# A change to a kernel

A Trainium2 kernel in Tile. Each change is traced through the code before it is run; then its result is given, and at the end why.

## The inputs

From the reference program:

~~~python
D_MODEL = 2048
BATCH = 1
SEQ = 256
DEPTH = 1
POOL_WIDTH = D_MODEL // 2
POOL_WINDOWS = (2, 4, 8, 16)
N_POOL_GROUPS = len(POOL_WINDOWS)
POOL_GROUP = POOL_WIDTH // N_POOL_GROUPS
N_Q_HEADS = 16
N_KV_HEADS = 4
GROUP = N_Q_HEADS // N_KV_HEADS
HEAD_DIM = D_MODEL // N_Q_HEADS
NSA_WIDTH = N_Q_HEADS * HEAD_DIM
KV_WIDTH = N_KV_HEADS * HEAD_DIM
CMP_BLOCK = 32
CMP_STRIDE = 16
CMP_HIDDEN = 2 * HEAD_DIM
SEL_BLOCK = 64
N_SEL = 16
WINDOW = 512
Q_BLOCK = 128
ROPE_THETA = 10000.0
EPS = 1e-6
NEG = -1e30
FORCE = 1e6
N_BRANCHES = 2
IN_SPLITS = (POOL_WIDTH, POOL_WIDTH, NSA_WIDTH, KV_WIDTH, KV_WIDTH, KV_WIDTH, KV_WIDTH,
             KV_WIDTH, KV_WIDTH, NSA_WIDTH, 3 * N_Q_HEADS)
D_IN = sum(IN_SPLITS)
HEAD_DIM_2 = 128
N_HEADS_A = D_MODEL // 256
N_KV_A = max(1, N_HEADS_A // 4)
N_HEADS_B = D_MODEL // 256
GRID_W = 64
NA_ROWS = 8
NA_COLS = 16
ROPE_AXIS_DIM = HEAD_DIM_2 // 2
D_FF = -(-(8 * D_MODEL) // (3 * 256)) * 256
NORM_EPS = 1e-6
def setup_inputs(seed=0):
    out = dict(first_inputs(seed))
    for name, value in second_inputs(seed + 1).items():
        if name != "x":
            out[name + "_2"] = value
    return out
def setup_inputs(seed=0):
    import zlib
    import numpy as np
    out = dict(_drawn_inputs(seed))
    spreads = {}
    factors = {'cmp_pe_k': 8.0,
     'cmp_w1_k': 3.286,
     'cmp_w2_k': 3.148,
     'cmp_pe_v': 7.384,
     'b_merge': 8.0,
     'b_ada_2': 3.214,
     'norm1_w_2': 8.0,
     'q_norm_w_2': 8.0,
     'k_norm_w_2': 8.0,
     'nat_rpb_2': 8.0,
     'norm2_w_2': 3.652}
    for name, (base, spread) in spreads.items():
        noise = np.random.default_rng([zlib.crc32(name.encode()), seed]).standard_normal(out[name].shape)
        drawn = base * np.exp(spread * noise) if base else spread * noise
        out[name] = __import__('jax').numpy.asarray(drawn.astype(out[name].dtype))
    for name, factor in factors.items():
        out[name] = (out[name] * factor).astype(out[name].dtype)
    return out
~~~

## The kernel

This version passes the check below. Parts that the changes do not touch are left out, as marked.

~~~python
from collections import deque
from contextlib import ExitStack
import numpy as np
import concourse.bass as bass
import concourse.tile as tile
from concourse import mybir
from concourse._compat import with_exitstack
F32 = mybir.dt.float32
F32R = mybir.dt.float32r
AF = mybir.ActivationFunctionType
ALU = mybir.AluOpType
AX = mybir.AxisListType
PSUM = bass.MemoryType.PSUM
D = 2048
S = 256
KD = D // 128
# ... lines 17 to 19 left out
SCALE = 128.0 ** -0.5
# ... lines 21 to 34 left out
HI_BUFS = 4
LOOK = HI_BUFS - 1
ST_BUFS = 3
class Job:
    def __init__(self, src, units, width=2048, kind="w"):
        self.src = src
        self.units = units
        self.width = width
        self.kind = kind
        self.before = None
        self.st = None
@with_exitstack
def two_block_kernel(ctx: ExitStack, tc: tile.TileContext, A, out: bass.AP):
    nc = tc.nc
    const = ctx.enter_context(tc.tile_pool(name="const", bufs=1))
    arena = ctx.enter_context(tc.tile_pool(name="arena", bufs=1))
    wts = ctx.enter_context(tc.tile_pool(name="wts", bufs=1))
    work = ctx.enter_context(tc.tile_pool(name="work", bufs=1))
    psum = ctx.enter_context(tc.tile_pool(name="psum", bufs=1, space=PSUM))
    ctx.enter_context(tc.manual_schedule())
    V, ACT, PE, SP = nc.vector, nc.scalar, nc.tensor, nc.sync
    def big(name, dtype=F32, shape=(128, KD, S)):
        return arena.tile(list(shape), dtype, tag="L16", name=name, bufs=7)
    def quarter(name):
        return arena.tile([128, 4, S], F32, tag="S4", name=name, bufs=4)
    def t1(name="t1"):
        return work.tile([128, S], F32, tag="t1", name=name, bufs=5)
    def sml(w, name="sml"):
        return work.tile([128, w], F32, tag="sml", name=name, bufs=16, padded_shape=[128, 16])
    def p_mm(name="mm"):
        return psum.tile([128, 512], F32, tag="mm", name=name, bufs=3)
    def p_sc(name="sc"):
        return psum.tile([128, 512], F32, tag="sc", name=name, bufs=2)
    def p_tp(name="tp"):
        return psum.tile([128, 512], F32, tag="tp", name=name, bufs=2)
    def p_pv(name="pv"):
        return psum.tile([128, 512], F32, tag="pv", name=name, bufs=1)
    def tt(o, a, b, op):
        V.tensor_tensor(o, a, b, op)
    def mul(o, a, b):
        V.tensor_tensor(o, a, b, ALU.mult)
    def add(o, a, b):
        V.tensor_tensor(o, a, b, ALU.add)
# ... lines 78 to 82 left out
    xt = big("xt")
    ACT.dma_start(cols, A["cols"])
    for qd in range(4):
        SP.dma_start(xt[:, 4 * qd:4 * qd + 4], A["xT"][:, 4 * qd:4 * qd + 4])
    ACT.dma_start(tabs, A["tabs"])
    def col(name, i=0, n=1):
        o, _ = COLS[name]
        return cols[:, o + i:o + i + n]
    def tab(name):
        o, w = TABS[name]
        return tabs[:, o:o + w]
    ident = tab("ident")
    ones = const.tile([128, 128], F32, name="ones")
    V.memset(ones, 1.0)
    eps = const.tile([128, 1], F32, name="eps")
    V.memset(eps, EPS)
    mod = const.tile([128, 96], F32, name="mod")
# ... lines 100 to 114 stand in the diff
            if it is not None:
                it[age]()
                if age == len(it) - 1:
                    pipe[age] = None
        while pipe and pipe[-1] is None:
            pipe.pop()
    def drain():
        while bg or items or any(x is not None for x in pipe):
            tick()
    def ws(src, K, order, rhs, post, N=S):
        tiles = [(n, k) for n in order for k in range(K)]
        st = {}
        def unit(part):
            def f(hi, lo):
                for j, (n, k) in enumerate(part):
                    if k == 0:
                        st[n] = p_mm()
                    ps = st[n][:, :N]
                    xh, xl = rhs(n, k)
                    wh, wl = hi[:, j * 128:(j + 1) * 128], lo[:, j * 128:(j + 1) * 128]
                    PE.matmul(ps, wh, xh, start=(k == 0), stop=False)
                    PE.matmul(ps, wh, xl, start=False, stop=False)
                    PE.matmul(ps, wl, xh, start=False, stop=(k == K - 1))
                    if k == K - 1:
                        post(n, st.pop(n)[:, :N])
            return f
        jobs = []
        assert len(tiles) % 16 == 0
        for i in range(0, len(tiles), 16):
            jobs.append(Job(src[i // 16], [unit(tiles[i:i + 8]), unit(tiles[i + 8:i + 16])]))
        return jobs
    def astat(src, N, lhs, post, K=KD, width=2048):
        kc = width // N
        st = {}
        def unit(ks):
            def f(hi, lo):
                for j, k in enumerate(ks):
                    if k == 0:
                        st[0], st[1] = p_mm(), p_mm()
                    xh, xl = lhs(k)
                    wh, wl = hi[:, j * N:(j + 1) * N], lo[:, j * N:(j + 1) * N]
                    for t in range(2):
                        sl = slice(t * 128, (t + 1) * 128)
                        ps = st[t][:, :N]
                        PE.matmul(ps, xh[:, sl], wh, start=(k == 0), stop=False)
                        PE.matmul(ps, xl[:, sl], wh, start=False, stop=False)
                        PE.matmul(ps, xh[:, sl], wl, start=False, stop=(k == K - 1))
                    if k == K - 1:
                        for t in range(2):
                            post(t, st.pop(t)[:, :N])
            return f
        jobs = []
        for i in range(0, K, kc):
            ks = list(range(i, i + kc))
            jobs.append(Job(src[i // kc], [unit(ks[:kc // 2]), unit(ks[kc // 2:])], width=width))
        return jobs
    ada_jobs = deque()
    ada_acc = {}
    def ada_reduce(p):
# ... lines 174 to 185 stand in the diff
            src = A["ada"][_k * 256:(_k + 1) * 256, _p * 1024:(_p + 1) * 1024]
            j = Job(src.rearrange("(a p) n -> p a n", p=128), None, kind="ada")
            j.p, j.k = _p, _k
            ada_jobs.append(j)
    def load(j):
        j.st = wts.tile([128, 2048], F32, tag="stage", name="stage", bufs=ST_BUFS)
        dst = j.st[:, :j.width]
# ... lines 193 to 195 left out
    def split(j, half):
        if j.kind == "ada":
            if j.k == 0:
                ada_reduce(j.p - 1)()
                ada_acc[j.p] = work.tile([128, 1024], F32, tag="ada", name="ada", bufs=1)
            acc = ada_acc[j.p]
            for a in range(2):
                w = j.st[:, a * 1024:(a + 1) * 1024]
                k = 2 * j.k + a
                if k == 0:
                    V.tensor_scalar(acc, w, cact[:, 0:1], None, op0=ALU.mult)
# ... lines 207 to 213 stand in the diff
        lo = wts.tile([128, 1024], F32R, tag="lo", name="lo", bufs=HI_BUFS)[:, :h]
        src = j.st[:, half * h:(half + 1) * h]
        split_to(hi, lo, src)
        return hi, lo
    class Stream:
        def __init__(self):
            self.jobs = []
            self.units = []
# ... lines 222 to 224 left out
            self.hl = {}
        def add(self, jobs):
            for j in jobs:
                i = len(self.jobs)
                self.jobs.append(j)
                if j.kind == "ada":
                    self.units.append((i, 0, True))
                else:
                    self.units += [(i, 0, False), (i, 1, True)]
        def start_loads(self):
            while self.n_load < min(ST_BUFS, len(self.jobs)):
                load(self.jobs[self.n_load])
                self.n_load += 1
        def split_one(self):
            if self.n_split >= len(self.units):
                return
            i, half, last = self.units[self.n_split]
            j = self.jobs[i]
            self.hl[self.n_split] = split(j, half)
            self.n_split += 1
            if last and self.n_load < len(self.jobs):
                nj = self.jobs[self.n_load]
                load(nj)
                self.n_load += 1
        def weight_units(self, a, b):
            return sum(1 for u in range(a, b) if self.jobs[self.units[u][0]].kind == "w")
        def step(self):
            u = self.n_mm
            i, half, last = self.units[u]
            j = self.jobs[i]
            while self.n_split < len(self.units) and self.weight_units(u, self.n_split) < HI_BUFS:
                self.split_one()
            hl = self.hl.pop(u)
            self.n_mm += 1
            if j.kind == "ada":
                return
            if half == 0 and j.before is not None:
                j.before()
            j.units[half](*hl)
            if last:
                tick()
        def run(self, upto=None):
            end = len(self.units) if upto is None else upto
            while self.n_mm < end:
                self.step()
    stream = Stream()
    def rope(ps, dst, cos, sin):
        a, b = t1("rs"), t1("rc")
        mul(a[0:64], ps[64:128], sin[64:128])
        mul(a[64:128], ps[0:64], sin[0:64])
        mul(b, ps, cos)
        add(dst, a, b)
    def sums(acc, m):
        ps = p_pv("sums")
        for j in range(m):
            for t in range(2):
                PE.matmul(ps[:, 2 * j + t:2 * j + t + 1], acc[:, j, t * 128:(t + 1) * 128],
                          ones[:, 0:1], start=True, stop=True)
        return ps
    def rstd_of(src, n):
        r = sml(n, "rstd")
        ACT.activation(r, src, AF.Sqrt, bias=eps, scale=1.0 / D)
        V.reciprocal(r, r)
        return r
    def spread(rcol, name):
        dg = t1("dg")
        for t in range(2):
            V.tensor_scalar(dg[:, t * 128:(t + 1) * 128], ident, rcol[:, t:t + 1], None, op0=ALU.mult)
        ps = p_pv("spread")
        PE.matmul(ps[:, :S], ones, dg, start=True, stop=True)
# ... lines 295 to 304 stand in the diff
    W2 = pool_a[:, 2720:2720 + 544].rearrange("p (n t) -> p n t", n=2)
    pooled = big("pooled", F32R, (128, 2, 8, S))
    graw = big("graw", F32, (128, 8, S))
    nc.gpsimd.memset(pool_a, 0.0)
    def post_up(n, ps):
        mul(U[:, n, 16:], ps, R["bc"])
        if n % 2 == 1:
            g = n // 2
            cur, w = U[:, n - 1:n + 1], 1
            for nxt in (W1, W2, W1, W2)[:g + 1]:
                add(nxt[:, :, 16:], cur[:, :, 16:], cur[:, :, 16 - w:272 - w])
# ... lines 316 to 334 left out
    gm = {}
# ... lines 336 to 338 left out
        ACT.activation(b, a, AF.Sigmoid, bias=col("b_merge", n))
        gm[n] = b
    def post_po(n, ps):
        mul(R["part"][:, n], ps, gm.pop(n))
    def alloc_kv():
        kv = big("kv", F32, (128, 4, 1024))
        R["ks"] = kv[:, 0].rearrange("p (h t) -> p h t", h=4)
        R["kw"] = kv[:, 1].rearrange("p (h t) -> p h t", h=4)
        R["vs"] = kv[:, 2].rearrange("p (t n) -> p t n", t=2)
        R["vw"] = kv[:, 3].rearrange("p (t n) -> p t n", t=2)
        R["kraw"] = quarter("kraw")
        R["vraw"] = quarter("vraw")
        R["w2c"] = quarter("w2c")[:, 0:2].rearrange("p a (b e) -> p (a b) e", e=128)
        SP.dma_start(R["w2c"], A["w2c"])
# ... lines 353 to 358 stand in the diff
                add(kbf[:, a * 16:(a + 1) * 16, h, :],
                    rv[:, h, a:a + 15, :].rearrange("p n b -> p b n"),
# ... lines 361 to 367 stand in the diff
            if n == 3:
                R["kbk"] = kb_build(R["kraw"], col("pe_k", 0, 32))
        elif n < 8:
            mul(R["vraw"][:, n - 4], ps, R["bc"])
        elif n < 12:
            rope(ps, R["ks"][:, n - 8], tab("cos"), tab("sin"))
        else:
            rope(ps, R["kw"][:, n - 12], tab("cos"), tab("sin"))
    def post_v(dst):
        def f(t, ps):
# ... lines 378 to 386 stand in the diff
    vrep = const.tile([128, 4, 128], F32, name="vrep")
    def cmp_jobs(src, c, key):
        st = {}
        def unit(ls):
# ... lines 391 to 413 stand in the diff
            PE.matmul(ps[:, :64], R["w2c"][:, f2], hdn[:, 0, f2].rearrange("p h n -> p (h n)"),
                      start=(f2 == 0), stop=(f2 == 1))
        p4 = ps[:, :64].rearrange("p (h n) -> p h n", h=4)
        a, b = t1("kca"), t1("kcb")
        a4, b4 = (x[:, :64].rearrange("p (h n) -> p h n", h=4) for x in (a, b))
        cs = col("cosc", 0, 16)[:, None, :].to_broadcast([128, 4, 16])
        sn = col("sinc", 0, 16)[:, None, :].to_broadcast([128, 4, 16])
        mul(a4[0:64], p4[64:128], sn[64:128])
        mul(a4[64:128], p4[0:64], sn[0:64])
        mul(b4, p4, cs)
        add(kcT, a4, b4)
    def cmp_v():
        hrep = quarter("hrep").rearrange("p (f g) (r c) -> p f (g r) c", f=2, c=128)
        for f2 in range(2):
# ... lines 428 to 430 left out
        ps = p_pv("vc")
# ... lines 432 to 450 left out
    def push_group(g):
        pc = {}
        def c_s():
# ... lines 454 to 468 left out
        def c_n():
            e = pc["e"]
            s = sml(8, "smc")
            V.tensor_reduce(s, e, axis=AX.X, op=ALU.add)
            V.reciprocal(s, s)
            mul(s.rearrange("p (t h) -> p t h", t=2), s.rearrange("p (t h) -> p t h", t=2),
                gates[:, :, g * 4:g * 4 + 4, 0])
            mul(e, e, s[:, :, None].to_broadcast([128, 8, 16]))
            m1 = col("cm01", 0, 32).rearrange("p (t n) -> p t n", t=2)
            for t in range(2):
                mul(e[:, t * 4:t * 4 + 4], e[:, t * 4:t * 4 + 4],
                    m1[:, t][:, None, :].to_broadcast([128, 4, 16]))
        def c_t():
            tp = p_tp("tpc")
# ... lines 483 to 492 stand in the diff
        st = {}
        def s():
            sc = p_sc().rearrange("p (b k) -> p b k", b=2)
            q = qT[g][:, hh, t * 128:(t + 1) * 128]
            for b, kk in enumerate(("ks", "kw")):
                PE.matmul(sc[:, b, :n], q, R[kk][:, g, :n], start=True, stop=True)
            sm = work.tile([128, 2, S], F32, tag="sm", name="sm", bufs=2)
            add(sm[:, :, :n], sc[:, :, :n],
                tab("causal")[:, S - n:][:, None, :].to_broadcast([128, 2, n]))
            mx = sml(2, "mx")
            V.tensor_reduce(mx, sm[:, :, :n], axis=AX.X, op=ALU.max)
            V.tensor_scalar(mx, mx, -SCALE, None, op0=ALU.mult)
# ... lines 505 to 509 left out
        def nrm():
            sm, ss = st["sm"], st["ss"]
            V.reciprocal(ss, ss)
            mul(ss, ss, gates[:, t, h, 1:3])
            for b in range(2):
                ACT.activation(sm[:, b, :n], sm[:, b, :n], AF.Copy, scale=ss[:, b:b + 1])
        def tr():
            tp = p_tp().rearrange("p (b k) -> p b k", b=4)
            nb = 2 * (t + 1)
            for b in range(2):
                for kt in range(t + 1):
                    PE.transpose(tp[:, b * (t + 1) + kt], st["sm"][:, b, kt * 128:(kt + 1) * 128], ident)
# ... lines 522 to 532 stand in the diff
                              start=False, stop=(b == 1 and kt == t))
            of = t1("of")[:, :128]
            sl = slice(t * 128, (t + 1) * 128)
            mul(of, o, sg[g][:, hh, sl])
            if "o_hi" not in R:
                R["o_hi"], R["o_lo"] = big("o_hi", F32R), big("o_lo", F32R)
            split_to(R["o_hi"][:, h, sl], R["o_lo"][:, h, sl], of)
        return [s, nrm, tr, pv]
    def post_m1(n, ps):
        if n == 0:
            R["gm1"] = big("gm1")
        mul(R["gm1"][:, n], ps, R["bc"])
# ... lines 545 to 547 left out
        b = work.tile([128, S], F32, tag="gm", name="gm", bufs=3)
# ... lines 549 to 552 left out
    def load_xres():
# ... lines 554 to 556 left out
        R["acc"] = work.tile([128, 2, S], F32, tag="pT", name="acc", bufs=1)
    def sq_acc(n, x, scaled):
        acc = R["acc"]
        dst = acc if n == 0 else work.tile([128, 2, S], F32, tag="sm", name="sq", bufs=2)
# ... lines 561 to 569 left out
    up_gp = ws(A["wp"], KD, range(8), rhs_h, post_up) + ws(A["wp"][8:], KD, range(8), rhs_h, post_gp)
# ... lines 571 to 573 left out
    mix = ws(A["wmix"], 2, range(8), rhs_mix, post_mix)
    mix[0].before = alloc_y
    def rhs_y(n, k):
        return R["y"][:, 0, k], R["y"][:, 1, k]
    m0 = ws(A["wm0"], KD, range(16), rhs_h, post_m0)
    po = ws(A["wpo"], 8, range(16), rhs_y, post_po)
    mpo = []
    for i in range(8):
        mpo += [m0[2 * i], m0[2 * i + 1], po[i]]
# ... lines 583 to 596 stand in the diff
    for g in range(1, 4):
        qgm += qg[8 * g:8 * g + 8] + m1[2 * g - 2:2 * g]
    qgm += m1[6:]
    def rhs_o(n, k):
        return R["o_hi"][:, k], R["o_lo"][:, k]
    def rhs_m(n, k):
        return R["m_hi"][:, k], R["m_lo"][:, k]
    no = ws(A["wno"], KD, range(16), rhs_o, post_no)
    no[0].before = drain
    wo = ws(A["wo"], KD, range(16), rhs_m, post_wo)
    wo[0].before = load_xres
    def mixed(jobs, every, n_max):
        res, n = [], 0
        for i, j in enumerate(jobs):
            res.append(j)
            if (i + 1) % every == 0 and n < n_max and ada_jobs:
                res.append(ada_jobs.popleft())
                n += 1
# ... lines 615 to 712 stand in the diff
        kr = work.tile([128, S], F32, tag="gm", name="kr", bufs=3)
        rope(ps, kr, R["cos2k"], R["sin2k"])
        def f():
            p = p_pv("kms")
            PE.matmul(p[:, :S], ones, sqk, start=True, stop=True)
# ... lines 718 to 769 stand in the diff
            mx, ss = sml(2, "mx"), sml(2, "ss")
            if which == "a":
                V.tensor_reduce(mx, sc, axis=AX.X, op=ALU.max)
                mul(mx, mx, nscq[:, h])
# ... lines 774 to 780 stand in the diff
                src = sm
            for t in range(2):
                ACT.activation(sm[:, t], src[:, t], AF.Exp, bias=mx[:, t:t + 1],
                               scale=scq[:, h, t:t + 1] if which == "a" else 1.0,
                               accum_out=ss[:, t:t + 1])
            st["sm"], st["ss"] = sm, ss
        def nrm():
            V.reciprocal(st["ss"], st["ss"])
            for t in range(2):
                ACT.activation(st["sm"][:, t], st["sm"][:, t], AF.Copy, scale=st["ss"][:, t:t + 1])
        def tr():
            tp = p_tp().rearrange("p (k q) -> p k q", k=2)
            for kt in range(2):
                for t in range(2):
                    PE.transpose(tp[:, kt, t * 128:(t + 1) * 128],
                                 st["sm"][:, t, kt * 128:(kt + 1) * 128], ident)
            pT = work.tile([128, 2, S], F32, tag="pT", name="pT", bufs=1)
            ACT.activation(pT, tp, AF.Copy)
            st["pT"] = pT
# ... lines 800 to 807 stand in the diff
            dst = R["oa"] if which == "a" else R["ob"]
            split_to(dst[:, 0, h], dst[:, 1, h], o)
        return [s, nrm, tr, pv]
    def post_gate(n, ps):
        b = work.tile([128, S], F32, tag="gm", name="gm", bufs=3)
        ACT.activation(b, ps, AF.Sigmoid)
        gm[n] = b
    def post_oa(n, ps):
        if n == 0:
            R["part"] = big("part2")
        mul(R["part"][:, n], ps, gm.pop(n))
# ... lines 819 to 825 left out
    def post_wo2(n, ps):
        if n == 0:
            R["acc"] = work.tile([128, 2, S], F32, tag="pT", name="acc", bufs=1)
# ... lines 829 to 831 left out
        def f(n, k):
            return R[key][:, 0, k], R[key][:, 1, k]
# ... lines 834 to 836 left out
    qaj = ws(A["wqa"], KD, range(8), rhs_h, post_qa)
    vbj = astat(A["wvb"], 512, lhs_h, post_vb(0)) + astat(A["wvb"][4:], 512, lhs_h, post_vb(1))
    kqj = ws(A["wkqb"], KD, range(16), rhs_h, post_kqb)
    gaj = ws(A["wga"], KD, range(16), rhs_h, post_gate)
    oaj = ws(A["woa"], 8, range(16), rhs_of("oa"), post_oa)
    gbj2 = ws(A["wgb2"], KD, range(16), rhs_h, post_gate)
    obj = ws(A["wob"], 8, range(16), rhs_of("ob"), post_ob)
    wo2 = ws(A["wo2"], KD, range(16), rhs_m, post_wo2)
    jl = kaj + vaj + qaj + vbj + kqj
    for i in range(8):
        jl += [gaj[2 * i], gaj[2 * i + 1], oaj[i]]
    obj[0].before = drain
# ... lines 849 to 868 stand in the diff
        def post_gu(n, ps):
            f, r = divmod(n, 2)
            i = f - n0
            if r == 0:
                if i == 0:
                    hid[p] = (big("f_hi", F32R), big("f_lo", F32R))
                sgt[f] = work.tile([128, S], F32, tag="gm", name="sgt", bufs=3)
                ACT.activation(sgt[f], ps, AF.Silu)
            else:
                b = sgt.pop(f)
                mul(b, ps, b)
                split_to(hid[p][0][:, i], hid[p][1][:, i], b)
        def post_dn(n, ps):
            V.scalar_tensor_tensor(R["x"][:, n], ps, modc(5, n), R["x"][:, n], op0=ALU.mult, op1=ALU.add)
            if p == 2:
                if n == 0:
                    R["acc"] = work.tile([128, 2, S], F32, tag="pT", name="acc", bufs=1)
                sq_acc(n, R["x"][:, n], False)
        def rhs_f(n, k):
            return hid[p][0][:, k], hid[p][1][:, k]
        return (ws(A["wgu"][2 * n0:], KD, range(2 * n0, 2 * (n0 + cnt)), rhs_h, post_gu),
                ws(A["wd"][n0:], cnt, range(16), rhs_f, post_dn))
    fj = []
# ... lines 892 to 902 stand in the diff
    rb = spread(r1, "bc")
    fin = big("fin")
    for k in range(KD):
        V.scalar_tensor_tensor(fin[:, k], R["x"][:, k], col("fin2", k), rb, op0=ALU.mult, op1=ALU.mult)
        if k % 4 == 3:
            SP.dma_start(out[:, k - 3:k + 1], fin[:, k - 3:k + 1])
def _tiles(w, order=None):
    k, n = w.shape[0] // 128, w.shape[1] // 128
    t = w.reshape(k, 128, n, 128).transpose(2, 0, 1, 3)
    if order is not None:
        t = t[order]
    t = t.reshape(n * k // 16, 16, 128, 128).transpose(0, 2, 1, 3)
    return np.ascontiguousarray(t).reshape(n * k // 16, 128, 2048)
def _rows(w, n):
    k = w.shape[0] // 128
    kc = 2048 // n
# ... lines 919 to 923 left out
def _arrays(I):
# ... lines 925 to 975 left out
    rr, cidx = t // 64, t % 64
    cs = np.clip(cidx - 8, 0, 48)
    ok = (cidx[None] >= cs[:, None]) & (cidx[None] < cs[:, None] + 16)
    ir = rr[None] - rr[:, None] + 7
    ic = np.clip(cidx[None] - cidx[:, None] + 15, 0, 30)
    b = np.where(ok[None], a["nat_rpb_2"][0][:, ir, ic], f(NEG))
    r["bias"] = np.ascontiguousarray(b.reshape(8, 2, 128, S).transpose(0, 2, 1, 3))
    w = a["w_in"][0]
    o = np.cumsum([0, 1024, 1024, 2048, 512, 512, 512, 512, 512, 512, 2048, 48])
    u_p, g_p, q, kc, vc, ks, vs, kw, vw, gn, gb = [w[:, o[i]:o[i + 1]] for i in range(11)]
    r["wp"] = _tiles(np.concatenate([u_p, g_p], 1))
    mx = a["pool_mix"][0].reshape(4, 2, 128, 2, 128).transpose(2, 0, 3, 1, 4)
    r["wmix"] = np.ascontiguousarray(mx).reshape(1, 128, 2048)
    r["wm0"] = _tiles(a["w_merge"][0][:, :D])
    r["wm1"] = _tiles(a["w_merge"][0][:, D:])
# ... lines 991 to 997 stand in the diff
    qg = np.stack([q.reshape(D, 4, 512), gn.reshape(D, 4, 512)], 2).reshape(D, 4096)
    r["wqg"] = _tiles(qg)
    r["wno"] = _tiles(a["w_nsa_out"][0])
    r["wo"] = _tiles(a["w_out"][0])
    r["ada"] = a["w_ada_2"][0]
    w = a["w_in_2"][0]
    o = np.cumsum([0, 1024, 256, 256, 1024, 1024, 1024, 2048, 2048])
    qa, ka, va, qb, kb, vb, ga, gb = [w[:, o[i]:o[i + 1]] for i in range(8)]
    def halves(m):
        return m.reshape(D, -1, 128)[:, :, perm].reshape(D, -1)
    r["wka"] = _tiles(halves(ka))
    r["wva"] = _rows(va, 256)
# ... lines 1010 to 1022 left out
def kernel(**inputs):
# ... lines 1024 to 1027 left out
    A = {k: nc.dram_tensor(f"in_{k}", v.shape, mybir.dt.from_np(v.dtype), kind="ExternalInput").ap()
# ... lines 1029 to 1035 left out
~~~

## The check

Each version is built for the chip and then run in the instruction-level simulator with its race detector on. The run must end, and the outputs must be finite and agree with the reference within bounds. A version can fail by a data race, a semaphore race, a deadlock, NaN or inf, wrong values, a read of memory that it has not written, or a refusal by the build. The simulator fills memory that was never written with NaN and refuses most reads of bytes that still belong to an earlier tile. Tile gives a tile its slot at its first write; tiles of one tag take their slots in the order in which the code first writes them, while other ready work may be reordered; a deadlock over slots is found when the kernel is built.

## Change 1, to the kernel above

~~~diff
--- before.py
+++ after.py
@@ -100,15 +100,23 @@
     cact = const.tile([128, 16], F32, name="cact")
     def modc(j, k=None):
         return mod[:, j * 16:(j + 1) * 16] if k is None else mod[:, j * 16 + k:j * 16 + k + 1]
-    bg = deque()
+    bg = []
     pipe = []
     items = deque()
+    clock = [0]
+    def later(fn, wait=1):
+        bg.append((clock[0] + wait, fn))
+    def push_item(stages, wait=2):
+        items.append((clock[0] + wait, stages))
     def tick():
-        if bg:
-            bg.popleft()()
+        clock[0] += 1
+        due = [e for e in bg if e[0] <= clock[0]]
+        for e in due:
+            bg.remove(e)
+            e[1]()
         if not items and not any(x is not None for x in pipe):
             return
-        new = items.popleft() if items else None
+        new = items.popleft()[1] if items and items[0][0] <= clock[0] else None
         pipe.insert(0, new)
         for age in range(len(pipe) - 1, -1, -1):
             it = pipe[age]
@@ -174,12 +182,16 @@
         def f():
             if p not in ada_acc:
                 return
-            ps = p_pv("adap")
-            for i in range(8):
-                PE.matmul(ps[:, i:i + 1], ada_acc[p][:, i * 128:(i + 1) * 128], ones[:, 0:1],
-                          start=True, stop=True)
-            del ada_acc[p]
-            add(mod[:, p * 8:(p + 1) * 8], ps[:, :8], col("b_ada", p * 8, 8))
+            acc = ada_acc.pop(p)
+            for q in range(2):
+                tp = p_tp("adat").rearrange("p (b k) -> p b k", b=4)
+                for i in range(4):
+                    c = (4 * q + i) * 128
+                    PE.transpose(tp[:, i], acc[:, c:c + 128], ident)
+                sm = sml(4, "adas")
+                V.tensor_reduce(sm, tp, axis=AX.X, op=ALU.add)
+                c = p * 8 + q * 4
+                add(mod[:, c:c + 4], sm, col("b_ada", c, 4))
         return f
     for _p in range(12):
         for _k in range(8):
@@ -207,7 +219,7 @@
                 else:
                     V.scalar_tensor_tensor(acc, w, cact[:, k:k + 1], acc, op0=ALU.mult, op1=ALU.add)
             if j.k == 7:
-                bg.append(ada_reduce(j.p))
+                later(ada_reduce(j.p), 3)
             return None
         h = j.width // 2
         hi = wts.tile([128, 1024], F32R, tag="hi", name="hi", bufs=HI_BUFS)[:, :h]
@@ -295,10 +307,10 @@
         bc = work.tile([128, S], F32, tag=name, name=name, bufs=3 if name == "gm" else 1)
         ACT.activation(bc, ps[:, :S], AF.Copy)
         return bc
-    h_hi, h_lo = big("h_hi", F32R), big("h_lo", F32R)
+    R = {}
+    h_hi, h_lo = R["h"] = big("h_hi", F32R), big("h_lo", F32R)
     def rhs_h(n, k):
-        return h_hi[:, k], h_lo[:, k]
-    R = {}
+        return R["h"][0][:, k], R["h"][1][:, k]
     pool_a = big("pool_a", F32, (128, 4096))
     U = pool_a[:, 0:8 * 272].rearrange("p (n t) -> p n t", n=8)
     W1 = pool_a[:, 2176:2176 + 544].rearrange("p (n t) -> p n t", n=2)
@@ -353,6 +365,7 @@
     def kb_build(raw, pe):
         kbf = big("kbf", F32, (128, 4096))[:, :1920].rearrange("p (l h n) -> p l h n", l=32, h=4)
         kb = big("kb", F32R, (128, 2, 2048))
+        nc.gpsimd.memset(kb[:, :, 1920:].bitcast(F32), 0.0)
         rv = raw.rearrange("p h (n b) -> p h n b", b=16)
         for h in range(4):
             for a in range(2):
@@ -361,7 +374,7 @@
                     pe[:, a * 16:(a + 1) * 16, None].to_broadcast([128, 16, 15]))
         fl = kbf.rearrange("p l h n -> p (l h n)")
         split_to(kb[:, 0, :1920], kb[:, 1, :1920], fl)
-        return kb[:, :, :1920].rearrange("p c (l x) -> p c l x", l=32)
+        return kb
     def post_kv(n, ps):
         if n < 4:
             mul(R["kraw"][:, n], ps, R["bc"])
@@ -378,9 +391,16 @@
             ACT.activation(R[dst][:, t], ps, AF.Copy, scale=R["rcol"][:, t:t + 1])
         return f
     gates = const.tile([128, 2, 16, 3], F32, name="gates")
-    def post_gb(t, ps):
-        ACT.activation(gates[:, t], ps.rearrange("p (h c) -> p h c", c=3), AF.Sigmoid,
-                       scale=R["rcol"][:, t:t + 1])
+    def post_gb(n, ps):
+        gt = t1("gt")
+        ACT.activation(gt, ps, AF.Copy)
+        def f():
+            tp = p_tp("gtt").rearrange("p (b k) -> p b k", b=4)
+            for t in range(2):
+                PE.transpose(tp[:, t], gt[:, t * 128:(t + 1) * 128], ident)
+                ACT.activation(gates[:, t], tp[:, t, :48].rearrange("p (h c) -> p h c", c=3),
+                               AF.Sigmoid, scale=R["rcol"][:, t:t + 1])
+        later(f, 1)
     hdn = const.tile([128, 2, 2, 4, 16], F32, name="hdn")
     nc.gpsimd.memset(hdn, 0.0)
     kcT = const.tile([128, 4, 16], F32, name="kcT")
@@ -391,23 +411,28 @@
             def f(hi, lo):
                 kb = R[key]
                 for j, l in enumerate(ls):
-                    for f2 in range(2):
-                        if l == 0:
-                            st[f2] = p_mm()
-                        ps = st[f2][:, :60]
-                        sl = slice(j * 256 + f2 * 128, j * 256 + f2 * 128 + 128)
-                        PE.matmul(ps, hi[:, sl], kb[:, 0, l], start=(l == 0), stop=False)
-                        PE.matmul(ps, hi[:, sl], kb[:, 1, l], start=False, stop=False)
-                        PE.matmul(ps, lo[:, sl], kb[:, 0, l], start=False, stop=(l == 31))
-                        if l == 31:
-                            ACT.activation(hdn[:, c, f2, :, 0:15],
-                                           st.pop(f2)[:, :60].rearrange("p (h n) -> p h n", h=4),
-                                           AF.Silu)
+                    if l == 0:
+                        st[0] = p_mm()
+                    ps = st[0][:, :S]
+                    kh, kl = kb[:, 0, l * 60:l * 60 + 128], kb[:, 1, l * 60:l * 60 + 128]
+                    wh, wl = hi[:, j * S:(j + 1) * S], lo[:, j * S:(j + 1) * S]
+                    PE.matmul(ps, kh, wh, start=(l == 0), stop=False)
+                    PE.matmul(ps, kl, wh, start=False, stop=False)
+                    PE.matmul(ps, kh, wl, start=False, stop=(l == 31))
                 if ls[-1] == 31:
-                    bg.append(cmp_k if c == 0 else cmp_v)
+                    ht = t1("ht")
+                    ACT.activation(ht, st.pop(0)[:, :S], AF.Silu)
+                    later(lambda: cmp_t(c, ht), 1)
             return f
         return [Job(src[i], [unit(range(8 * i, 8 * i + 4)), unit(range(8 * i + 4, 8 * i + 8))])
                 for i in range(4)]
+    def cmp_t(c, ht):
+        tp = p_tp("hdt").rearrange("p (f k) -> p f k", f=4)
+        for f2 in range(2):
+            PE.transpose(tp[:, f2], ht[:, f2 * 128:(f2 + 1) * 128], ident)
+            V.tensor_copy(hdn[:, c, f2, :, 0:15],
+                          tp[:, f2, 0:60].rearrange("p (h n) -> p h n", h=4))
+        later(cmp_k if c == 0 else cmp_v, 1)
     def cmp_k():
         ps = p_pv("kc")
         for f2 in range(2):
@@ -483,10 +508,10 @@
             PE.transpose(tp[:, :128], pc["e"].rearrange("p a n -> p (a n)"), ident)
             pc["T"] = work.tile([128, 128], F32, tag="pcT", name="pcT", bufs=2)
             ACT.activation(pc["T"], tp[:, :128], AF.Copy)
-        items.append([c_s, c_n, c_t])
+        push_item([c_s, c_n, c_t])
         for hh in range(4):
             for t in range(2):
-                items.append(item1(g, hh, t, pc))
+                push_item(item1(g, hh, t, pc))
     def item1(g, hh, t, pc):
         h = g * 4 + hh
         n = 128 * (t + 1)
@@ -522,11 +547,12 @@
             pT = work.tile([128, 4, 128], F32, tag="pT", name="pT", bufs=1)
             ACT.activation(pT[:, :nb], tp[:, :nb], AF.Copy)
             st["pT"] = pT
-        def pv():
             pcm = work.tile([128, 128], F32, tag="pcm", name="pcm", bufs=1)
             V.tensor_scalar(pcm, pc["T"], col("rowmask", t * 4 + hh), None, op0=ALU.mult)
+            st["pcm"] = pcm
+        def pv():
             o = p_pv()[:, :128]
-            PE.matmul(o, vrep[:, g], pcm, start=True, stop=False)
+            PE.matmul(o, vrep[:, g], st["pcm"], start=True, stop=False)
             for b, vv in enumerate(("vs", "vw")):
                 for kt in range(t + 1):
                     PE.matmul(o, R[vv][:, kt, g * 128:(g + 1) * 128], st["pT"][:, b * (t + 1) + kt],
@@ -583,14 +609,14 @@
     kvj = ws(A["wkv"], KD, range(16), rhs_h, post_kv)
     kvj[0].before = alloc_kv
     def lhs_h(k):
-        return h_hi[:, k], h_lo[:, k]
+        return rhs_h(0, k)
     vj = astat(A["wv"], 512, lhs_h, post_v("vs")) + astat(A["wv"][4:], 512, lhs_h, post_v("vw"))
-    gbj = astat([A["wgb"]], 48, lhs_h, post_gb, width=768)
+    gbj = ws(A["wgb"], KD, range(1), rhs_h, post_gb)
     ckj = cmp_jobs(A["wc"], 0, "kbk")
     cvj = cmp_jobs(A["wc"][4:], 1, "kbv")
     def build_kbv():
         R["kbv"] = kb_build(R["vraw"], col("pe_v", 0, 32))
-    ckj[1].before = build_kbv
+    gbj[0].before = build_kbv
     qg = ws(A["wqg"], KD, range(32), rhs_h, post_qg)
     m1 = ws(A["wm1"], KD, range(16), rhs_h, post_m1)
     qgm = qg[:8]
@@ -615,98 +641,64 @@
         return res
     first = up_gp[:4]
     stream.add(first)
-    stream.add(mixed(up_gp[4:] + mix + mpo + kvj + ckj + vj + gbj + cvj, 2, 34))
+    kc = kvj[:8]
+    for i in range(4):
+        kc += [kvj[8 + i], ckj[i]]
+    kc += vj[:2] + gbj
+    for i in range(4):
+        kc += [kvj[12 + i], cvj[i]]
+    kc += vj[2:]
+    stream.add(up_gp[4:8])
+    stream.add(mixed(up_gp[8:] + mix + mpo + kc, 2, 34))
     stream.add(mixed(qgm, 8, 3))
     stream.add(mixed(no + wo, 2, 11))
-    stream.start_loads()
-    def xsplit(k):
-        ACT.activation(h_hi[:, k], xt[:, k], AF.Copy, scale=col("norm_w", k))
-        V.scalar_tensor_tensor(h_lo[:, k], xt[:, k], col("norm_w", k), h_hi[:, k].bitcast(F32),
-                               op0=ALU.mult, op1=ALU.subtract)
-    for k in range(8):
-        xsplit(k)
-    stream.split_one()
-    for k in range(8, 16):
-        xsplit(k)
-    stream.split_one()
-    stream.split_one()
-    sq = big("sq")
-    for qd in range(4):
-        s4 = slice(4 * qd, 4 * qd + 4)
-        ACT.activation(sq[:, s4], xt[:, s4], AF.Square)
-    add(sq[:, 0:8], sq[:, 0:8], sq[:, 8:16])
-    add(sq[:, 0:4], sq[:, 0:4], sq[:, 4:8])
-    add(sq[:, 0:2], sq[:, 0:2], sq[:, 2:4])
-    add(sq[:, 0:1], sq[:, 0:1], sq[:, 1:2])
-    held = []
-    def held_post(post):
-        def f(n, ps):
-            held.append((post, n, ps))
-        return f
-    hold = {"on": True}
-    _pu = post_up
-    first_jobs = ws(A["wp"], KD, range(2), rhs_h, held_post(post_up))
-    for j, fj in zip(first[:2], first_jobs):
-        j.units = fj.units
-    stream.step()
-    stream.step()
-    ps = sums(sq, 1)
-    rc = rstd_of(ps[:, 0:2], 2)
-    R["rcol"] = const.tile([128, 2], F32, name="rcol1")
-    V.tensor_copy(R["rcol"], rc)
-    stream.step()
-    stream.step()
-    R["bc"] = spread(R["rcol"], "bc")
-    for nm in ("cos", "sin"):
-        mul(tab(nm), tab(nm), R["bc"])
-    ACT.activation(cact, col("c", 0, 16), AF.Silu)
-    for post, n, p in held:
-        post(n, p)
-    stream.run()
-    drain()
     a1 = const.tile([128, 16], F32, name="a1")
     af = const.tile([128, 16], F32, name="af")
-    R2 = {}
-    V.scalar_tensor_tensor(a1, modc(1), 1.0, col("norm1", 0, 16), op0=ALU.add, op1=ALU.mult)
-    mul(af, a1, col("fin_w", 0, 16))
-    h_hi, h_lo = big("h_hi2", F32R), big("h_lo2", F32R)
-    ps = sums(R["acc"], 2)
-    r1 = rstd_of(ps[:, 0:2], 2)
-    rr = sml(2, "rr")
-    mul(rr, r1, r1)
-    mul(rr, rr, ps[:, 2:4])
-    r2 = rstd_of(rr, 2)
-    mul(rr, r1, r2)
-    rrb = spread(rr, "bc")
-    r1b = spread(r1, "gm")
-    def hsplit(k, x, acol, bc, sh):
-        t = t1("hx")
-        V.scalar_tensor_tensor(t, x, acol, bc, op0=ALU.mult, op1=ALU.mult)
-        ACT.activation(h_hi[:, k], t, AF.Identity, bias=sh)
-        V.scalar_tensor_tensor(h_lo[:, k], t, sh, h_hi[:, k].bitcast(F32), op0=ALU.add, op1=ALU.subtract)
-    for k in range(KD):
-        hsplit(k, R["x"][:, k], af[:, k:k + 1], rrb, modc(0, k))
-    for nm, w in (("k", "kn"), ("q", "qn")):
-        for c in ("cos2", "sin2"):
-            R[c + nm] = tab(c if nm == "q" else c[:3])
-            ACT.activation(R[c + nm], tab(c), AF.Copy, scale=col(w))
-    def xb_step(k):
-        def f():
-            V.scalar_tensor_tensor(R["x"][:, k], R["x"][:, k], col("fin_w", k), r1b,
-                                   op0=ALU.mult, op1=ALU.mult)
-        return f
-    for k in range(KD):
-        bg.append(xb_step(k))
-    a_t = big("a_t", F32, (128, 4096))
-    qa = a_t[:, 0:2048].rearrange("p (h t) -> p h t", h=8)
-    ka = a_t[:, 2048:2560].rearrange("p (h t) -> p h t", h=2)
-    va = a_t[:, 2560:3072].rearrange("p (t n) -> p t n", t=2)
-    kvb = big("kvb", F32, (128, 4096))
-    kb = kvb[:, 0:2048].rearrange("p (h t) -> p h t", h=8)
-    vb = kvb[:, 2048:4096].rearrange("p (t n) -> p t n", t=2)
     ms = const.tile([128, 8, 2], F32, name="ms")
     scq = const.tile([128, 8, 2], F32, name="scq")
     nscq = const.tile([128, 8, 2], F32, name="nscq")
+    B = {}
+    def hsplit(k, x, acol, bc, sh):
+        hh, hl = R["h"]
+        t = t1("hx")
+        V.scalar_tensor_tensor(t, x, acol, bc, op0=ALU.mult, op1=ALU.mult)
+        ACT.activation(hh[:, k], t, AF.Identity, bias=sh)
+        V.scalar_tensor_tensor(hl[:, k], t, sh, hh[:, k].bitcast(F32), op0=ALU.add, op1=ALU.subtract)
+    def start_block2():
+        drain()
+        V.scalar_tensor_tensor(a1, modc(1), 1.0, col("norm1", 0, 16), op0=ALU.add, op1=ALU.mult)
+        mul(af, a1, col("fin_w", 0, 16))
+        R["h"] = big("h_hi2", F32R), big("h_lo2", F32R)
+        ps = sums(R["acc"], 2)
+        r1 = rstd_of(ps[:, 0:2], 2)
+        rr = sml(2, "rr")
+        mul(rr, r1, r1)
+        mul(rr, rr, ps[:, 2:4])
+        r2 = rstd_of(rr, 2)
+        mul(rr, r1, r2)
+        rrb = spread(rr, "bc")
+        for k in range(KD):
+            hsplit(k, R["x"][:, k], af[:, k:k + 1], rrb, modc(0, k))
+        r1b = spread(r1, "gm")
+        for nm, w in (("k", "kn"), ("q", "qn")):
+            for c in ("cos2", "sin2"):
+                R[c + nm] = tab(c if nm == "q" else c[:3])
+                ACT.activation(R[c + nm], tab(c), AF.Copy, scale=col(w))
+        def xb_step(k):
+            def f():
+                V.scalar_tensor_tensor(R["x"][:, k], R["x"][:, k], col("fin_w", k), r1b,
+                                       op0=ALU.mult, op1=ALU.mult)
+            return f
+        for k in range(KD):
+            later(xb_step(k), 2 + k)
+        a_t = big("a_t", F32, (128, 4096))
+        B["qa"] = a_t[:, 0:2048].rearrange("p (h t) -> p h t", h=8)
+        B["ka"] = a_t[:, 2048:2560].rearrange("p (h t) -> p h t", h=2)
+        B["va"] = a_t[:, 2560:3072].rearrange("p (t n) -> p t n", t=2)
+        kvb = big("kvb", F32, (128, 4096))
+        B["kb"] = kvb[:, 0:2048].rearrange("p (h t) -> p h t", h=8)
+        B["vb"] = kvb[:, 2048:4096].rearrange("p (t n) -> p t n", t=2)
+        R["oa"] = big("oa", F32R, (128, 2, 8, S))
     def post_ka(n, ps):
         sqk = t1("sqk")
         ACT.activation(sqk, ps, AF.Square)
@@ -718,52 +710,50 @@
             r = t1("rk")
             ACT.activation(r, p[:, :S], AF.Sqrt, bias=eps, scale=1.0 / 128)
             V.reciprocal(r, r)
-            mul(ka[:, n], kr, r)
-        bg.appendleft(f)
+            mul(B["ka"][:, n], kr, r)
+        later(f)
     def post_va(t, ps):
-        ACT.activation(va[:, t], ps, AF.Copy)
+        ACT.activation(B["va"][:, t], ps, AF.Copy)
     def post_qa(n, ps):
         sqq = t1("sqq")
         ACT.activation(sqq, ps, AF.Square)
-        rope(ps, qa[:, n], R["cos2q"], R["sin2q"])
+        rope(ps, B["qa"][:, n], R["cos2q"], R["sin2q"])
         def f():
-            p = p_pv("qms")
+            p = p_tp("qms").rearrange("p (b k) -> p b k", b=4)
             for t in range(2):
-                PE.matmul(p[:, t:t + 1], sqq[:, t * 128:(t + 1) * 128], ones[:, 0:1],
-                          start=True, stop=True)
-            V.tensor_copy(ms[:, n], p[:, 0:2])
+                PE.transpose(p[:, t], sqq[:, t * 128:(t + 1) * 128], ident)
+            V.tensor_reduce(ms[:, n], p[:, 0:2], axis=AX.X, op=ALU.add)
             if n == 7:
                 ACT.activation(ms, ms, AF.Sqrt, bias=eps, scale=1.0 / 128)
                 V.reciprocal(ms, ms)
                 V.tensor_scalar(scq, ms, SCALE, None, op0=ALU.mult)
                 V.tensor_scalar(nscq, ms, -SCALE, None, op0=ALU.mult)
                 for h in range(8):
-                    items.append(item2(h, "a"))
-        bg.appendleft(f)
+                    push_item(item2(h, "a"))
+        later(f)
     def post_vb(j):
         def f(t, ps):
-            ACT.activation(vb[:, t, j * 512:(j + 1) * 512], ps, AF.Copy)
+            ACT.activation(B["vb"][:, t, j * 512:(j + 1) * 512], ps, AF.Copy)
         return f
     qb = {}
     def post_kqb(n, ps):
         h, r = divmod(n, 2)
         if r == 0:
-            ACT.activation(kb[:, h], ps, AF.Copy)
+            ACT.activation(B["kb"][:, h], ps, AF.Copy)
             if h % 4 == 0:
                 qb[h // 4] = quarter("qb")
             bt = work.tile([128, 2, S], F32, tag="bias", name="bias", bufs=1)
             SP.dma_start(bt, A["bias"][h])
-            R2["bias", h] = bt
+            B["bias", h] = bt
         else:
             ACT.activation(qb[h // 4][:, h % 4], ps, AF.Copy)
-            items.append(item2(h, "b"))
-    R["oa"] = big("oa", F32R, (128, 2, 8, S))
+            push_item(item2(h, "b"))
     def item2(h, which):
         st = {}
         def s():
             sc = p_sc().rearrange("p (t k) -> p t k", t=2)
-            q = qa[:, h] if which == "a" else qb[h // 4][:, h % 4]
-            k = ka[:, h // 4] if which == "a" else kb[:, h]
+            q = B["qa"][:, h] if which == "a" else qb[h // 4][:, h % 4]
+            k = B["ka"][:, h // 4] if which == "a" else B["kb"][:, h]
             for t in range(2):
                 PE.matmul(sc[:, t], q[:, t * 128:(t + 1) * 128], k, start=True, stop=True)
             sm = work.tile([128, 2, S], F32, tag="sm", name="sm", bufs=2)
@@ -774,7 +764,7 @@
                 src = sc
             else:
                 V.scalar_tensor_tensor(sm.rearrange("p t k -> p (t k)"), sc.rearrange("p t k -> p (t k)"),
-                                       SCALE, R2["bias", h].rearrange("p t k -> p (t k)"),
+                                       SCALE, B["bias", h].rearrange("p t k -> p (t k)"),
                                        op0=ALU.mult, op1=ALU.add)
                 V.tensor_reduce(mx, sm, axis=AX.X, op=ALU.max)
                 V.tensor_scalar(mx, mx, -1.0, None, op0=ALU.mult)
@@ -800,8 +790,8 @@
         def pv():
             o = p_pv()[:, :S]
             for kt in range(2):
-                v = va[:, kt, (h // 4) * 128:(h // 4) * 128 + 128] if which == "a" else \
-                    vb[:, kt, h * 128:(h + 1) * 128]
+                v = B["va"][:, kt, (h // 4) * 128:(h // 4) * 128 + 128] if which == "a" else \
+                    B["vb"][:, kt, h * 128:(h + 1) * 128]
                 PE.matmul(o, v, st["pT"][:, kt], start=(kt == 0), stop=(kt == 1))
             if which == "b" and "ob" not in R:
                 R["ob"] = big("ob", F32R, (128, 2, 8, S))
@@ -849,20 +839,17 @@
     for i in range(8):
         jl += [gbj2[2 * i], gbj2[2 * i + 1], obj[i]]
     jl += wo2
-    s2 = Stream()
-    stream = s2
-    s2.add(mixed(jl, 2, 48))
-    s2.start_loads()
-    s2.run()
-    drain()
+    jl[0].before = start_block2
+    stream.add(mixed(jl, 2, 60))
     a2 = const.tile([128, 16], F32, name="a2")
-    V.scalar_tensor_tensor(a2, modc(4), 1.0, col("norm2", 0, 16), op0=ALU.add, op1=ALU.mult)
-    h_hi, h_lo = big("h_hi3", F32R), big("h_lo3", F32R)
-    ps = sums(R["acc"], 1)
-    r1 = rstd_of(ps[:, 0:2], 2)
-    rb = spread(r1, "bc")
-    for k in range(KD):
-        hsplit(k, R["x"][:, k], a2[:, k:k + 1], rb, modc(3, k))
+    def start_ffn():
+        drain()
+        V.scalar_tensor_tensor(a2, modc(4), 1.0, col("norm2", 0, 16), op0=ALU.add, op1=ALU.mult)
+        R["h"] = big("h_hi3", F32R), big("h_lo3", F32R)
+        ps = sums(R["acc"], 1)
+        rb = spread(rstd_of(ps[:, 0:2], 2), "bc")
+        for k in range(KD):
+            hsplit(k, R["x"][:, k], a2[:, k:k + 1], rb, modc(3, k))
     hid = {}
     sgt = {}
     def make_ff(p, n0, cnt):
@@ -892,11 +879,54 @@
     for p, (n0, cnt) in enumerate(FF_PARTS):
         gu, dn = make_ff(p, n0, cnt)
         fj += gu + dn
-    s3 = Stream()
-    s3.add(fj)
+    fj[0].before = start_ffn
+    stream.add(fj)
     assert not ada_jobs
-    s3.start_loads()
-    s3.run()
+    stream.start_loads()
+    def xsplit(k):
+        ACT.activation(h_hi[:, k], xt[:, k], AF.Copy, scale=col("norm_w", k))
+        V.scalar_tensor_tensor(h_lo[:, k], xt[:, k], col("norm_w", k), h_hi[:, k].bitcast(F32),
+                               op0=ALU.mult, op1=ALU.subtract)
+    for k in range(8):
+        xsplit(k)
+    stream.split_one()
+    for k in range(8, 16):
+        xsplit(k)
+    stream.split_one()
+    stream.split_one()
+    sq = big("sq")
+    for qd in range(4):
+        s4 = slice(4 * qd, 4 * qd + 4)
+        ACT.activation(sq[:, s4], xt[:, s4], AF.Square)
+    add(sq[:, 0:8], sq[:, 0:8], sq[:, 8:16])
+    add(sq[:, 0:4], sq[:, 0:4], sq[:, 4:8])
+    add(sq[:, 0:2], sq[:, 0:2], sq[:, 2:4])
+    add(sq[:, 0:1], sq[:, 0:1], sq[:, 1:2])
+    held = []
+    def held_post(post):
+        def f(n, ps):
+            held.append((post, n, ps))
+        return f
+    hold = {"on": True}
+    _pu = post_up
+    first_jobs = ws(A["wp"], KD, range(2), rhs_h, held_post(post_up))
+    for j, fj in zip(first[:2], first_jobs):
+        j.units = fj.units
+    stream.step()
+    stream.step()
+    ps = sums(sq, 1)
+    rc = rstd_of(ps[:, 0:2], 2)
+    R["rcol"] = const.tile([128, 2], F32, name="rcol1")
+    V.tensor_copy(R["rcol"], rc)
+    stream.step()
+    stream.step()
+    R["bc"] = spread(R["rcol"], "bc")
+    for nm in ("cos", "sin"):
+        mul(tab(nm), tab(nm), R["bc"])
+    ACT.activation(cact, col("c", 0, 16), AF.Silu)
+    for post, n, p in held:
+        post(n, p)
+    stream.run()
     drain()
     ps = sums(R["acc"], 1)
     r1 = rstd_of(ps[:, 0:2], 2)
@@ -991,7 +1021,7 @@
     r["wpo"] = _tiles(a["w_pool_out"][0])
     r["wkv"] = _tiles(np.concatenate([kc, vc, ks, kw], 1))
     r["wv"] = np.concatenate([_rows(vs, 512), _rows(vw, 512)])
-    r["wgb"] = np.ascontiguousarray(gb.reshape(KD, 128, 48).transpose(1, 0, 2)).reshape(128, 768)
+    r["wgb"] = _tiles(np.concatenate([gb, np.zeros((D, 80), f)], 1))
     def cmpw(v):
         return v.reshape(4, 8, 128, 256).transpose(0, 2, 1, 3).reshape(4, 128, 2048)
     r["wc"] = np.concatenate([cmpw(a["cmp_w1_k"][0]), cmpw(a["cmp_w1_v"][0])])
~~~

### Trace

1. Hunks in order.
- `bg` becomes a list of due times, with `later`, `push_item` and `clock`.
- `ada_reduce` moves from `pv` matmuls to `tp` transposes plus a `sml` reduce. `split` queues it with wait 3.
- `h_hi, h_lo` go behind `R["h"]`.
- `kb_build` zeroes `kb[:, :, 1920:]` and returns the whole tile (tag L16).
- `post_gb` becomes a `ws` post with a `t1` tile and `tp` transposes.
- `cmp_jobs` swaps its operands and keeps one `mm` tile instead of two; `cmp_t` is new.
- Items go through `push_item`. `pcm` moves from `pv` to `tr`.
- `gbj` becomes a `ws` job, and `build_kbv` hangs on it.
- The job list is reordered as `kc`. One stream replaces three, with `start_block2` and `start_ffn` as `before` hooks.
- Block-2 tiles move into `B`. The host pads `wgb` to 128 columns.

2. Ticks. `step` runs a job's units and then `tick()` on its last unit. An entry queued with wait 1 inside that unit is due in the same tick. A further `later(..., 1)` from inside a due entry waits for the next tick, because `due` was built before. `drain` loops while `bg or items or any(...)`, and each tick raises the clock, so every entry comes due and the Python loop ends.

3. Ada. Twelve `_p` times eight `_k` gives 96 jobs. Does the new order still use all of them before `assert not ada_jobs`? The first mixed list has `up_gp[8:]` 8, `mix` 1, `mpo` 24 and `kc` 8+8+2+1+8+6 = 33, which is 66 jobs and 33 ada jobs. The `qgm` list takes 3 and `no + wo` takes 11, so 47 in all. `jl` has 2+2+8+8+16+24+24+16 = 100 jobs, with room for 50; 49 remain. The assertion holds. At `start_block2` groups p = 0 to 4 are complete, and `modc(0)` and `modc(1)` need only p = 0 to 3.
The reduce itself: transposing `acc[:, c:c+128]` puts the column index on partitions, and the sum over X is the old sum over partitions. The four transposes fill 512 fp32, one bank. It closes.

4. `kb_build`. At l = 31 the slice is `1860:1988`. Bytes from 1920 up come from the memset and those below from `split_to`, so each read byte is written. Does `kb` now take a slot before `kbf`? It does, but live L16 tiles there are `h_hi`, `h_lo`, `part`, `kb` and `kbf`, with `kv` later first written at n = 8; that is at most 6 of 7. For `kbv`, all `ckj` jobs have run before `gbj[0].before`, so `kbk` is free. Whether the builder objects to zeros written through a float32 view of an F32R tile is not stated by the Trainium skill.

5. `cmp_jobs` arithmetic. `matmul(ps, kh, wh)` gives out[60+ rows, 256 hidden], and rows 60 to 127 mix in neighbouring columns but are finite. `cmp_t` transposes each 128-column half and copies columns `0:60` as (h n), which matches the (l h n) layout. N = 256 fits one bank.

6. `mm` banks. `p_mm` has `bufs=3`, and the PSUM tags add to 3+2+2+1 = 8 banks, so no bank is spare. Which accumulators stay open across jobs in `kc`?
First stretch: `kvj[8], ckj[0], kvj[9], ckj[1], ...`. `ckj[0]` writes `st[0] = p_mm()` at l == 0 and frees it after l == 31 in `ckj[3]`. Each `kvj` job has K = 16 tiles, so it opens and closes one tile. That is two open at once, which fits.

7. Next stretch: `kc += vj[:2] + gbj`. `vj` starts with `astat(A["wv"], 512, ...)`: `kc = width // N` = 4 and K = 16, giving four jobs for "vs". `st[0], st[1] = p_mm(), p_mm()` happens at k == 0 in `vj[0]`; `post(t, st.pop(t)...)` happens only at k == 15, in `vj[3]`. `vj[:2]` covers k = 0 to 7. Two banks therefore stay open after `vj[1]`.

8. Follow the third bank.
- `gbj`: opens the third and closes it, with the ACT copy into `gt`.
- `kvj[12]`: opens the third and closes it through `rope`.
- `cvj[0]`: at l == 0 opens the third and keeps it until l == 31 in `cvj[3]`.
- `kvj[13]`: at k == 0 calls `p_mm()` and writes a fourth tile.
All three slots are now held: two by the "vs" sums, whose last matmuls are in `vj[3]`, and one by the `cvj` sum, whose last is in `cvj[3]`. In the list both come after `kvj[13]`: `cvj[3]` ends the loop, and `kc += vj[2:]` stands after it.

9. Could reordering of ready work rescue it? To free a bank, either `cvj[1..3]` or `vj[2..3]` must pass `kvj[13]`. Their weights need `hi` and `lo` slots, `HI_BUFS = 4`, first written in code order. `kvj[13]` holds two units. `cvj[1]` takes the other two; suppose that it ran ahead. Then `kvj[14]` takes those two slots. It needs an `mm` tile first written after that of `kvj[13]`, so it is blocked too. All four `hi` slots then belong to blocked jobs, and neither `cvj[2]` nor `vj[2]` can be split. The cycle stays closed: the `kvj[13]` bank waits for `vj[3]` or `cvj[3]`, which wait for `hi` slots that `kvj[13]` and `kvj[14]` hold. In strict order it closes even sooner.

10. Did the old order avoid this? There `vj` ran whole, with 2 banks, `ckj` held two beside one-at-a-time work, and `cvj` started after `vj` and `gbj`. The overlap of `vj`'s pair with `cvj` is new. Ada jobs, interleaved by `mixed`, use no `mm` tile and free none.

11. Remaining places, briefly. `post_gb` transposes all 128 padded rows and reads `:48`, all written. `pcm` with `bufs=1` is written in `tr` and read in the next stage; `tick` runs older ages first, so the earlier item's `pv` is issued before the next `tr`. `rhs_h` looks up `R["h"]` at matmul time, after the `before` hook. The `qa`, `ka`, `va`, `kb` and `vb` keys of `B` are set in `start_block2` before the posts that read them.

12. Weighing. The build should find a slot cycle on tag `mm` at `kvj[13]`: four accumulators against three banks, on every schedule. The F32R view in step 4 is only a possible refusal. The forecast is a deadlock found while the kernel is built, before any value is computed.

Verdict before the run: it deadlocks (chance of passing: 4 in 100).

### Result

The version deadlocked.

~~~text
DeadlockException: Deadlock detected!
Tile mm_4104 (needed by I-4105, InstMatmult from kernel.py::143) is waiting for a slot of tag 'mm' (without tag= or offset=, a tile's tag is its name) of pool 'psum' (bufs=3); all of that tag's slots are held by mm_3838, mm_3839, mm_4069.
Tile hi_4133 (needed by I-4135, InstActivation from kernel.py::79) is waiting for a slot of tag 'hi' (without tag= or offset=, a tile's tag is its name) of pool 'wts' (bufs=4); all of that tag's slots are held by hi_4029, hi_4063, hi_4082, hi_4098.
Tile stage_4171 (needed by I-4172, InstDMACopy from kernel.py::207) is waiting for a slot of tag 'stage' (without tag= or offset=, a tile's tag is its name) of pool 'wts' (bufs=3); all of that tag's slots are held by stage_4067, stage_4102, stage_4131.
If the tiles on a line above must be live at the same time, raise bufs= for their tag or give some of them another tag.
  line 1061, in kernel: with tile.TileContext(nc) as tc:
~~~

## Trying a fix

Step 8 found this fault: mm_4104 is the fourth accumulator, and the held mm_3838, mm_3839 and mm_4069 fit its two "vs" sums and its `cvj` sum. The hi and stage lines follow from it. A repair must close the "vs" pair before `cvj[0]`, so the cut in `vj` belongs at 4.

~~~diff
--- before.py
+++ after.py
@@ -645,8 +645,8 @@
     for i in range(4):
         kc += [kvj[8 + i], ckj[i]]
-    kc += vj[:2] + gbj
+    kc += vj[:4] + gbj
     for i in range(4):
         kc += [kvj[12 + i], cvj[i]]
-    kc += vj[2:]
+    kc += vj[4:]
     stream.add(up_gp[4:8])
     stream.add(mixed(up_gp[8:] + mix + mpo + kc, 2, 34))
~~~

The "vs" pair now closes in `vj[3]`, and the "vw" pair opens only after `cvj[3]`. Open `mm` tiles then peak at two, or at three while an earlier sum is still to be read by its `post`. The job total stays 33, so the ada count is unchanged. The main risk is a fault that the deadlock hid, above all the memset through a float32 view of the F32R tile `kb`, or a slot count in the merged stream. Chance of passing: 69 in 100.

The patched version passed the check.

The run confirms that cutting `vj` at 4 removes the deadlock and that nothing behind it fails the check; the patched version was not run on a chip. The patch cures the fault for the check. It only moves `vj[2]` and `vj[3]` from after the `cvj` loop to before `gbj`; the rest of the new order stays.

"must close the "vs" pair before `cvj[0]`" is too strong: placing `kvj[13]` to `kvj[15]` ahead of `cvj[0]` would also fit three banks.

## Why change 1 failed

The rule that decides the case is the one stated with the check: tiles of one tag are first written in code order, and each first write needs a free slot, here among the three `mm` banks. An accumulator keeps its slot until its last matmul and its `post` have run.

Before the change the list ran `vj` whole and started `cvj` after it and after `gbj`. The "vs" pair was therefore closed before the `cvj` sums opened.

On a chip. The build stops while the instructions are being ordered, so no program exists and nothing reaches a chip.

The trace in hindsight. The forecast was right, by the real cause, which steps 7 and 8 found.

Step 10 is false in "`ckj` held two beside one-at-a-time work": the old list was `mpo + kvj + ckj + vj + gbj + cvj`, so `ckj` ran after all of `kvj` and was interleaved with no other `mm` user.

Step 9 guessed at reordering. The message fits its strict-order branch: the four held `hi` tiles are numbered below the waiting `mm` tile, so they likely belong to `kvj[13]` and `cvj[1]`, and `cvj[1]` had likely not run ahead.

Step 4's doubt about the float32 view is settled for the check, since the patched version keeps that memset and passed.

To carry over. When a job list is re-interleaved, count the accumulators open while each job runs, those it opens itself included, against the tag's `bufs`. At the boundary before `kvj[13]` only three were open; the fourth is the one that `kvj[13]` opens. A slice such as `vj[:2]` that cuts an `astat` group before its last k leaves two slots held across everything placed between it and the group's last job.
